# A change to a kernel

A Trainium2 kernel in raw Bass. Each change is traced through the code before it is run; then its result is given, and at the end why.

## The inputs

From the reference program:

~~~python
D_MODEL = 1024
BATCH = 1
SEQ = 128
DEPTH = 1
DEC_BATCH = 1
DEC_SEQ = 1024
PAST_LEN = 256
GRID_W = 64
MIX_WIDTH = D_MODEL
HG_WIDTH = MIX_WIDTH // 2
HG_HEAD_DIM = 128
HG_HEADS = HG_WIDTH // HG_HEAD_DIM
ATT_WIDTH = MIX_WIDTH - HG_WIDTH
HEAD_DIM = 64
N_HEADS = ATT_WIDTH // HEAD_DIM
N_KV_HEADS = 2
KV_WIDTH = N_KV_HEADS * HEAD_DIM
IN_WIDTH = 5 * HG_WIDTH + ATT_WIDTH + 2 * KV_WIDTH
D_FF = 128 * ((8 * D_MODEL // 3 + 127) // 128)
CHUNK = 16
Q_BLOCK = 128
ROPE_THETA = 10000.0
N_MOD = 9
ALPHA = (2.0 * DEPTH) ** 0.25
BETA = (8.0 * DEPTH) ** -0.25
LN_EPS = 1e-6
RMS_EPS = 1e-6
f32 = jnp.float32
kernel_name = "hymba_hgrn2_gqa_macaron_deepnorm_prefix_dit_step"
_drawn_inputs = setup_inputs
def setup_inputs(seed: int = 0) -> dict:
    key = jax.random.key(seed)
    ks = jax.random.split(key, 24)
    nrm = lambda k, shape, scale: scale * jax.random.normal(k, shape, f32)
    d = D_MODEL
    col_scale = jnp.ones((IN_WIDTH,), f32)
    col_scale = col_scale.at[HG_WIDTH:2 * HG_WIDTH].set(BETA).at[IN_WIDTH - KV_WIDTH:].set(BETA)
    return {
        "x_prompt": nrm(ks[0], (BATCH, SEQ, d), 1.0),
        "x_sample": nrm(ks[1], (DEC_BATCH, DEC_SEQ, d), 1.0),
        "cache_k": nrm(ks[2], (DEC_BATCH, DEPTH, PAST_LEN, N_KV_HEADS, HEAD_DIM), 1.0),
        "cache_v": nrm(ks[3], (DEC_BATCH, DEPTH, PAST_LEN, N_KV_HEADS, HEAD_DIM), 0.5),
        "state_hgrn_fwd": nrm(ks[4], (DEC_BATCH, DEPTH, HG_HEADS, HG_HEAD_DIM, HG_HEAD_DIM), 0.5),
        "state_hgrn_bwd": nrm(ks[5], (DEC_BATCH, DEPTH, HG_HEADS, HG_HEAD_DIM, HG_HEAD_DIM), 0.5),
        "c": nrm(ks[6], (DEC_BATCH, d), 1.0),
        "c_ctx": nrm(ks[7], (d,), 1.0),
        "w_mod": nrm(ks[8], (DEPTH, d, N_MOD * d), 0.5 * d ** -0.5),
        "b_mod": nrm(ks[9], (DEPTH, N_MOD * d), 0.02),
        "w_ffn1_in": nrm(ks[10], (DEPTH, d, 2 * D_FF), BETA * d ** -0.5),
        "w_ffn1_out": nrm(ks[11], (DEPTH, D_FF, d), BETA * D_FF ** -0.5),
        "w_ffn2_in": nrm(ks[12], (DEPTH, d, 2 * D_FF), BETA * d ** -0.5),
        "w_ffn2_out": nrm(ks[13], (DEPTH, D_FF, d), BETA * D_FF ** -0.5),
        "w_in": nrm(ks[14], (DEPTH, d, IN_WIDTH), d ** -0.5) * col_scale,
        "w_out": nrm(ks[15], (DEPTH, MIX_WIDTH, d), BETA * MIX_WIDTH ** -0.5),
        "q_norm_g": 1.0 + nrm(ks[16], (DEPTH, HEAD_DIM), 0.05),
        "k_norm_g": 1.0 + nrm(ks[17], (DEPTH, HEAD_DIM), 0.05),
        "hg_norm_g": 1.0 + nrm(ks[18], (DEPTH, HG_WIDTH), 0.05),
        "lb_logits_fwd": nrm(ks[19], (DEPTH + 1, HG_WIDTH), 0.5),
        "lb_logits_bwd": nrm(ks[20], (DEPTH + 1, HG_WIDTH), 0.5),
        "ln_g": 1.0 + nrm(ks[21], (DEPTH, 3, d), 0.05),
        "ln_b": nrm(ks[22], (DEPTH, 3, d), 0.02),
    }
def setup_inputs(seed=0):
    import zlib
    import numpy as np
    out = dict(_drawn_inputs(seed))
    spreads = {}
    factors = {'cache_k': 8.0,
     'cache_v': 8.0,
     'state_hgrn_fwd': 8.0,
     'state_hgrn_bwd': 8.0,
     'w_ffn1_in': 3.286,
     'w_ffn1_out': 3.288,
     'w_ffn2_in': 3.384,
     'w_ffn2_out': 3.376,
     'q_norm_g': 8.0,
     'hg_norm_g': 8.0}
    for name, (base, spread) in spreads.items():
        noise = np.random.default_rng([zlib.crc32(name.encode()), seed]).standard_normal(out[name].shape)
        drawn = base * np.exp(spread * noise) if base else spread * noise
        out[name] = __import__('jax').numpy.asarray(drawn.astype(out[name].dtype))
    for name, factor in factors.items():
        out[name] = (out[name] * factor).astype(out[name].dtype)
    return out
~~~

## The kernel

This version passes the check below. Parts that the changes do not touch are left out, as marked.

~~~python
from contextlib import ExitStack
import numpy as np
import concourse.bass as bass
from concourse import mybir
ALU = mybir.AluOpType
ACT = mybir.ActivationFunctionType
F32 = mybir.dt.float32
F16 = mybir.dt.float16
F32R = mybir.dt.float32r
I32 = mybir.dt.int32
AX_X = mybir.AxisListType.X
P = 128
D = 1024
KT = D // P
N_LAT, N_CTX = 1024, 128
TOK = N_LAT + N_CTX
NT = TOK // P
CTX_T = N_LAT // P
CH = 384
NCH = TOK // CH
TPC = CH // P
FF = 2816
NB = FF // P
GB = 2
NG = NB // GB
HGW = 512
HGH = 4
NH, NKV, DH = 8, 2, 64
# ... lines 29 to 31 left out
GRID_W = 64
N_MOD = 9
ALPHA = 2.0 ** 0.25
EPS = 1e-6
# ... lines 36 to 38 left out
SCAN = 32
# ... lines 40 to 47 left out
    def __init__(self, nc, base):
        self.nc, self.at = nc, base
# ... lines 50 to 55 left out
class Chain:
    def __init__(self, eng, sem):
        self.eng, self.sem, self.n = eng, sem, 0
    def __call__(self, ins):
        self.n += 1
        ins.then_inc(self.sem, 1)
        self.eng.wait_ge(self.sem, self.n)
class LoopChain(Chain):
    def begin(self, i, per, before=0):
# ... lines 65 to 71 left out
def power_of_two(nc, link, bound, q, s):
    link(nc.vector.tensor_scalar(q.bitcast(I32), bound.bitcast(I32), EXPONENT, None, ALU.bitwise_and))
    link(nc.vector.tensor_scalar(q, q, TINY, FULL, ALU.max, ALU.mult))
    link(nc.vector.reciprocal(s, q))
def spread_max(nc, K, out, column):
    return nc.tensor.matmul(out, column.broadcast_to([P, P]), K.ident[:], start=True, stop=True)
def largest(nc, out, x):
    return nc.vector.tensor_reduce(out, x, AX_X, ALU.max, apply_absolute_value=True)
class Feed:
    def __init__(self, K, ctx, nc, tag, src, tmp, banks, scale_i, shift_i, chunks=((0, 3), (3, 6), (6, 9))):
        self.K, self.nc, self.src, self.tmp, self.banks = K, nc, src, tmp, banks
        self.scale_i, self.shift_i, self.chunks = scale_i, shift_i, chunks
        sem = lambda n: K.semaphore(f"{tag}_{n}")
        self.turned, self.affine, self.hi, self.lo = sem("turned"), sem("affine"), sem("feed_hi"), sem("feed_lo")
# ... lines 86 to 99 left out
        K, nc, nb = self.K, self.nc, len(self.banks)
# ... lines 101 to 114 left out
    def scale(self, act, chunks=None):
# ... lines 116 to 118 left out
        K, nc = self.K, self.nc
# ... lines 120 to 127 left out
class Norm:
    def __init__(self, K, ctx, nc, tag, place, ln_i, gate_i, res_src, out_dst, gB, bB, xo, before=None):
        self.K, self.nc, self.ln_i, self.gate_i = K, nc, ln_i, gate_i
        self.res_src, self.out_dst, self.gB, self.bB, self.xo = res_src, out_dst, gB, bB, xo
        sem = lambda n: K.semaphore(f"{tag}_{n}")
        self.gate = place(f"{tag}_gate_rows", [P, 2, D])
        self.xs = place(f"{tag}_residual", [P, D])
        self.before = before
        if before is not None:
            self.gR, self.bR = place(f"{tag}_residual_ln_g", [P, D]), place(f"{tag}_residual_ln_b", [P, D])
        self.st = place(f"{tag}_stats", [P, 2, 6])
        self.mv = place(f"{tag}_meanvar", [P, NT, 2])
        self.rs = place(f"{tag}_rstd", [P, NT])
        self.half = place(f"{tag}_minus_half", [P, 1])
        self.gates, self.rows = sem("gate_rows_loaded"), sem("ln_rows_loaded")
        self.res, self.res_used = sem("residual_loaded"), sem("residual_used")
        self.chain, self.bn, self.rstd, self.z = sem("norm_chain"), sem("bn_done"), sem("rstd_done"), sem("z_done")
        self.pool_chain, self.xo_done, self.stored = sem("pool_chain"), sem("xo_done"), sem("x_stored")
    def load(self, sp, affine_free):
        K = self.K
# ... lines 148 to 165 left out
    def start(self, dve):
        self.link = Chain(dve, self.chain)
        if self.before is not None:
            dve.wait_ge(self.gates, 64)
            for rows in (self.gR, self.bR):
                self.link(self.nc.vector.tensor_scalar(rows[:], rows[:], ALPHA, None, ALU.mult))
    def sums(self, dve, t, Y, src=None, freed=None, inv=None):
# ... lines 173 to 198 left out
    def unit(self, dve, t, Y):
        dve.wait_ge(self.bn, t + 1)
        dve.wait_ge(self.rstd, t + 1)
        nc = self.nc
        nc.vector.tensor_scalar(Y[:, t, :], Y[:, t, :], self.mv[:, t, 0:1], self.rs[:, t:t + 1],
                                ALU.subtract, ALU.mult).then_inc(self.z, 1)
        if t == 0:
            dve.wait_ge(self.rows, 32)
        else:
            dve.wait_ge(self.stored, 16 * t)
        dve.wait_ge(self.z, t + 1)
        self.link(nc.vector.tensor_tensor(self.xo, Y[:, t, :], self.gB, ALU.mult))
        nc.vector.tensor_tensor(self.xo, self.xo, self.bB, ALU.add).then_inc(self.xo_done, 1)
    def pool(self, gp):
        nc = self.nc
        link = Chain(gp, self.pool_chain)
        link(nc.gpsimd.memset(self.half[:], -0.5))
        def rstd(t):
            gp.wait_ge(self.bn, t + 1)
            link(nc.gpsimd.tensor_scalar(self.rs[:, t:t + 1], self.mv[:, t, 1:2], EPS, None, ALU.add))
            nc.gpsimd.tensor_tensor(self.rs[:, t:t + 1], self.rs[:, t:t + 1], self.half[:], ALU.pow).then_inc(self.rstd, 1)
        for t in range(NT):
            rstd(t)
class Modulation:
    ROWS = (2, 5, 8)
    ORDER = (2, 3, 4, 6, 7, 5, 8)
    STEPS = 2 * KT
    picks = 10
    def __init__(self, K, nc, place, banks):
        self.K, self.nc = K, nc
        sem = lambda n: K.semaphore(f"mod_{n}")
# ... lines 230 to 232 left out
        self.row = place("gate_row", [4, 512])
# ... lines 234 to 246 left out
        self.w_used, self.chain, self.mod_ok, self.x_in = (sem(n) for n in ("w_used", "chain", "mod_ok", "x_in"))
# ... lines 248 to 250 left out
        self.summed, self.row_copied, self.row_out, self.late_read, self.late_ok = (
            sem(n) for n in ("summed", "row_copied", "rows_stored", "late_columns_read", "late_scaled"))
        self.w_mod = K.w_mod[0].rearrange("(k p) n -> p k n", p=P)
    def load_parameters(self, sp):
        K, rows1, rows2 = self.K, self.rows1, self.rows2
# ... lines 256 to 293 left out
        nc, K = self.nc, self.K
        link = Chain(gp, self.picked)
# ... lines 296 to 305 left out
        nc, K = self.nc, self.K
# ... lines 307 to 326 left out
    def sum_up(self, pe, n):
# ... lines 328 to 330 left out
        if m in self.ROWS:
            half = int(m == 5)
# ... lines 333 to 335 left out
        else:
            at = 16 * (3, 4, 6, 7).index(m)
# ... lines 338 to 347 left out
        K = self.K
# ... lines 349 to 356 left out
    def group(self, i):
        return self.K.mod[:, i * KT:(i + 1) * KT, :]
# ... lines 359 to 361 left out
        nc, K = self.nc, self.K
        self.link = link = Chain(dve, self.chain)
# ... lines 364 to 372 left out
        nc, K, link, bounds = self.nc, self.K, self.link, self.bounds
# ... lines 374 to 385 left out
    def step(self, dve, n):
# ... lines 387 to 389 left out
        load = 4 * g + k // 2
# ... lines 391 to 408 left out
        nc, K, M, link, bounds, ncol = self.nc, self.K, self.K.mod, self.link, self.bounds, self.ncol
# ... lines 410 to 435 left out
        nc, K, link, bounds = self.nc, self.K, self.link, self.bounds
# ... lines 437 to 443 left out
class Projections:
    CHUNKS = ((0, 1), (1, 3), (3, 6), (6, 9))
    W, NP, NH10 = 256, 3, NH + NKV
    def __init__(self, K, nc, place, banks, ring_at, odd_at, out_at):
        self.K, self.nc = K, nc
        W, NP, NH10 = self.W, self.NP, self.NH10
        sem = lambda n: K.semaphore(f"qkv_{n}")
# ... lines 451 to 455 left out
        self.part = [fixed(f"ffn1_gated_{i}", [P, D], out_at + 4096 * i) for i in range(2)]
# ... lines 457 to 460 left out
        self.gate = place("ffn1_gate_rows", [P, 2, D])
        self.rmax, self.wmax, self.wq, self.ws, self.winv = (
            place(f"qkv_w_{n}", [P, NP]) for n in ("row_max", "max", "unit", "scale", "inverse"))
        self.st, self.mv, self.rs = place("ffn1_stats", [P, 2, 6]), place("ffn1_meanvar", [P, NT, 2]), place("ffn1_rstd", [P, NT])
        self.ss, self.half = place("qkv_square_sums", [P, NT, NH10]), place("minus_half", [P, NH10])
# ... lines 466 to 468 left out
        self.raw_in, self.w_max, self.w_spread, self.w_scale, self.w_hi, self.w_lo = (
            sem(n) for n in ("w_loaded", "w_max", "w_max_spread", "w_scaled", "w_hi", "w_lo"))
        self.gates, self.res, self.res_used = sem("gates_loaded"), [sem("residual_even"), sem("residual_odd")], sem("residual_used")
        self.chain, self.bn, self.rstd, self.z, self.stored = (
            sem(n) for n in ("chain", "bn_done", "norm_rstd", "z_done", "z_stored"))
        self.acc, self.left, self.consts, self.squared, self.summed, self.qk_rstd, self.roped, self.pchain, self.cached = (
            sem(n) for n in ("accumulated", "left_psum", "consts", "squared", "summed", "rstd", "roped", "pool_chain", "cache_stored"))
# ... lines 476 to 493 left out
    def store(self, sp, old_h_read):
        K = self.K
# ... lines 496 to 513 left out
        nc, K, feed, W = self.nc, self.K, self.feed, self.W
# ... lines 515 to 572 left out
        nc, K, W, feed = self.nc, self.K, self.W, self.feed
# ... lines 574 to 616 left out
        nc, link = self.nc, self.link
# ... lines 618 to 626 left out
    def start(self, dve):
        self.link = Chain(dve, self.chain)
    def bracket(self, dve, t):
        nc, Y = self.nc, self.K.Y
        if t == 0:
            dve.wait_ge(self.gates, 32)
        dve.wait_ge(self.res[t % 2], 16 * (t // 2 + 1))
        self.link(nc.vector.tensor_tensor(Y[:, t, :], Y[:, t, :], self.gate[:, int(t == CTX_T), :], ALU.mult))
        nc.vector.scalar_tensor_tensor(Y[:, t, :], self.xs[t % 2][:], ALPHA, Y[:, t, :], ALU.mult, ALU.add).then_inc(self.res_used, 1)
    def vector(self, dve, py, hq, y_ready, y_added, done):
        nc, K, Y, feed, link, NH10 = self.nc, self.K, self.K.Y, self.feed, self.link, self.NH10
        def gated(t):
            part, v = self.part[t % 2], int(t == CTX_T)
            for half in range(2):
                m, cols = 2 * t + half, slice(half * 512, (half + 1) * 512)
# ... lines 642 to 652 left out
        def unit(t):
            dve.wait_ge(self.bn, t + 1)
            dve.wait_ge(self.rstd, t + 1)
            nc.vector.tensor_scalar(Y[:, t, :], Y[:, t, :], self.mv[:, t, 0:1], self.rs[:, t:t + 1],
                                    ALU.subtract, ALU.mult).then_inc(self.z, 1)
# ... lines 658 to 660 left out
        def turned(t):
# ... lines 662 to 669 left out
            A, B = self.ra[:].rearrange("p (h d) -> p h d", d=DH), self.rb[:].rearrange("p (h c s e) -> p h c s e", h=NH10, c=2, s=2)
# ... lines 671 to 731 left out
    def pool(self, gp):
        nc = self.nc
        link = Chain(gp, self.pchain)
        link(nc.gpsimd.memset(self.half[:], -0.5))
        def norm_root(t):
            gp.wait_ge(self.bn, t + 1)
            link(nc.gpsimd.tensor_scalar(self.rs[:, t:t + 1], self.mv[:, t, 1:2], EPS, None, ALU.add))
            nc.gpsimd.tensor_tensor(self.rs[:, t:t + 1], self.rs[:, t:t + 1], self.half[:, 0:1], ALU.pow).then_inc(self.rstd, 1)
        def qk_root(t):
            gp.wait_ge(self.summed, t + 1)
            link(nc.gpsimd.tensor_scalar(self.ss[:, t, :], self.ss[:, t, :], 1.0 / DH, EPS, ALU.mult, ALU.add))
            nc.gpsimd.tensor_tensor(self.ss[:, t, :], self.ss[:, t, :], self.half[:], ALU.pow).then_inc(self.qk_rstd, 1)
        for t in range(5):
            norm_root(t)
        qk_root(0)
        norm_root(5)
        qk_root(1)
        norm_root(6)
        norm_root(7)
# ... lines 751 to 769 stand in the diff
        sa = [place(f"{tag}_silu_{i}", [P, CH]) for i in range(2)]
        rmax, wmax, wq, ws, winv = (place(f"{tag}_win_{n}", [P, 2]) for n in ("row_max", "max", "unit", "scale", "inverse"))
        omax, oq, os_ = (place(f"{tag}_wout_{n}", [P, GB]) for n in ("max", "unit", "scale"))
        hmax = place(f"{tag}_h_max", [P, GB, NCH])
# ... lines 774 to 786 stand in the diff
        w_max, w_spread, w_scale, in_hi, in_lo = (sem(n) for n in ("win_max", "win_max_spread", "win_scaled", "win_hi", "win_lo"))
        out_in = [sem("wout_loaded_even"), sem("wout_loaded_odd")]
        o_scale, out_hi, out_lo = sem("wout_scaled"), sem("wout_hi"), sem("wout_lo")
        au, silu, hprod, h_hi, h_lo = sem("au_ready"), sem("silu_done"), sem("h_done"), sem("h_hi"), sem("h_lo")
        h_max, h_spread, h_scale = sem("h_max"), sem("h_max_spread"), sem("h_scaled")
        y_ready, y_added, chain = sem("y_ready"), sem("y_added"), sem("chain")
# ... lines 793 to 795 left out
        UPG = GB * NCH
        HPG = 2 * NT
        @block.sync
        def _(sp):
            def load_in(blk, par):
                for s in range(2):
                    sp.dma_start(wraw[par][:, s], wi_v[:, s, :, bass.ds(blk * P, P)]).then_inc(raw_in[par], 16)
            def load_out(blk, par):
                sp.dma_start(oraw[par][:], wo_v[:, bass.ds(blk, 1), :]).then_inc(out_in[par], 16)
            def group(i):
                sp.wait_ge(in_lo, i * GB + 2)
                load_in(i * GB + 3, 1)
                sp.wait_ge(in_lo, i * GB + 3)
                load_in(i * GB + 4, 0)
                sp.wait_ge(out_lo, i * GB + GB)
                for b in range(GB):
                    load_out(i * GB + (GB + b), b)
# ... lines 813 to 816 left out
            def first_group(i):
                done = Modulation.STEPS * (i - 1)
# ... lines 819 to 835 left out
                sp.wait_ge(out_lo, i * GB + GB)
# ... lines 837 to 850 left out
            sp.wait_ge(in_lo, 1)
            load_in(2, 0)
            if mod:
                mod.load_base(sp, 0)
                mod.loaded = 0
                late(0)
                for i in range(NG - 2):
# ... lines 858 to 863 stand in the diff
            load_in(NB - 1, 1)
            sp.wait_ge(out_lo, NB - GB)
            for b in range(GB):
                load_out(NB - GB + b, b)
            if mod:
                sp.wait_ge(mod.row_out, 96)
                qkv.load_gates(sp)
# ... lines 871 to 886 stand in the diff
                        if piece is not None and k % 2 == 0:
                            piece(half * KT // 2 + k // 2)
                        for w, a in PASSES:
                            last = nc.tensor.matmul(bank[:, 0:CH], win[b][w][:, half, k, :],
                                                    K.A[a][:, k, c * CH:(c + 1) * CH],
                                                    start=(n == 0), stop=(n == 3 * KT - 1))
                            n += 1
                last.then_inc(au, 1)
            def spread_win(blk, par):
# ... lines 896 to 904 stand in the diff
                for t in range(NT):
                    down_tile(i, t, bank_free)
            def down_tile(i, t, bank_free=None):
                pe.wait_ge(h_lo, i * UPG + GB * (t // TPC + 1))
                for half in range(2):
# ... lines 910 to 912 left out
                    pe.wait_ge(y_added, i * HPG + m + 1)
                    n = 0
                    for b in range(GB):
                        for a, w in PASSES:
                            last = nc.tensor.matmul(py[m % 3], h[a][:, b, t * P:(t + 1) * P],
                                                    wout[w][:, b, half * 512:(half + 1) * 512],
# ... lines 919 to 940 stand in the diff
            def opening_group():
                for k in range(KT):
                    mod.feed.turn_piece(pe, 0, k)
                for c in range(NCH):
                    pe.wait_ge(mod.feed.lo, KT * (c + 1))
# ... lines 946 to 948 left out
                pe.wait_ge(w_scale, 2)
# ... lines 950 to 952 left out
            def first_group(i):
# ... lines 954 to 965 left out
                if 2 <= i <= 8:
                    if mod.ORDER[i - 2] in mod.ROWS:
                        row = mod.ROWS.index(mod.ORDER[i - 2])
                        bank_free = lambda: pe.wait_ge(mod.row_copied, row + 1)
                        pe.wait_ge(y_added, (i - 1) * HPG + 3)
# ... lines 971 to 975 left out
                if i == 9:
                    pe.wait_ge(y_added, (i - 1) * HPG + 3)
                    qkv.spread(pe)
                    bank_free = lambda: pe.wait_ge(qkv.w_scale, 1)
# ... lines 980 to 982 left out
            if mod:
                mod.first_products(pe, spread_first)
                mod.first_spread(pe)
                opening_group()
                for i in range(1, NG):
                    first_group(i)
            else:
                spread_first()
# ... lines 991 to 1003 stand in the diff
                act.wait_ge(w_scale, blk + 1)
                nc.scalar.activation(win[par][0][:], wraw[par][:], ACT.Copy, scale=ws[:, par:par + 1]).then_inc(in_hi, 1)
            def wout_hi(i):
                act.wait_ge(o_scale, i + 1)
                for b in range(GB):
                    nc.scalar.activation(wout[0][:, b, :], oraw[b][:], ACT.Copy, scale=os_[:, b:b + 1]).then_inc(out_hi, 1)
            def hidden_hi(i, par):
                act.wait_ge(h_scale, i + 1)
                for c in range(NCH):
# ... lines 1013 to 1021 stand in the diff
            def group(i, par, first=False, last=False, row=None, weights=False):
                gate(i, 0, 0)
                if not first:
                    hidden_hi(i - 1, 1 - par)
                win_hi(i * GB + 1, 1)
# ... lines 1027 to 1029 left out
                    mod.copy_row(act, row)
                if weights:
                    qkv.weights_hi(act)
                if not last:
                    win_hi(i * GB + 2, 0)
                gate(i, 1, 0)
# ... lines 1036 to 1041 stand in the diff
                mod.feed.scale(act, (2,))
                win_hi(1, 1)
                gate(0, 0, 1)
                gate(0, 0, 2)
                win_hi(2, 0)
                gate(0, 1, 0)
# ... lines 1048 to 1050 left out
            if mod:
# ... lines 1052 to 1055 left out
                for i in range(1, NG):
                    m = mod.ORDER[i - 2] if 2 <= i <= 8 else None
                    group(i, i % 2, last=i == NG - 1, row=mod.ROWS.index(m) if m in mod.ROWS else None, weights=i == 9)
            else:
                win_hi(0, 0)
                group(0, 0, first=True)
                group(1, 1)
# ... lines 1063 to 1071 stand in the diff
            dve.sem_inc(hprod, 2)
            dve.sem_inc(y_added, 3)
            link = LoopChain(dve, chain)
            def win_max(blk, par, n):
                dve.wait_ge(raw_in[par], n * 32 + 32)
                largest(nc, rmax[:, par:par + 1], wraw[par][:].rearrange("p s k n -> p (s k n)")).then_inc(w_max, 1)
# ... lines 1078 to 1081 left out
            def win_scale(blk, par):
                win_power(blk, par)
                nc.vector.tensor_tensor(winv[:, par:par + 1], wq[:, par:par + 1], K.unit_a[:, unit_i:unit_i + 1],
                                        ALU.mult).then_inc(w_scale, 1)
                dve.wait_ge(w_scale, blk + 1)
            def win_lo(blk, par):
                dve.wait_ge(in_hi, blk + 1)
                nc.vector.scalar_tensor_tensor(win[par][1][:], wraw[par][:], ws[:, par:par + 1], win[par][0][:],
                                               ALU.mult, ALU.subtract).then_inc(in_lo, 1)
            def wout_scale(i):
                for b in range(GB):
                    dve.wait_ge(out_in[b], i * 16 + 16)
                    link(largest(nc, omax[:, b:b + 1], oraw[b][:]))
                link(nc.vector.tensor_scalar(oq[:].bitcast(I32), omax[:].bitcast(I32), EXPONENT, None, ALU.bitwise_and))
                link(nc.vector.tensor_scalar(oq[:], oq[:], TINY, FULL, ALU.max, ALU.mult))
                nc.vector.reciprocal(os_[:], oq[:]).then_inc(o_scale, 1)
            def wout_lo(i):
                dve.wait_ge(o_scale, i + 1)
                for b in range(GB):
# ... lines 1101 to 1109 stand in the diff
                                               ALU.mult, ALU.mult).then_inc(hprod, 1)
                dve.wait_ge(hprod, u + 3)
                link(largest(nc, hmax[:, b, c:c + 1], dst))
            def hidden_max(i):
                link(nc.vector.tensor_reduce(hrow[:], hmax[:], AX_X, ALU.max))
                link(nc.vector.tensor_tensor(hrow[:], hrow[:], oq[:], ALU.mult))
                nc.vector.tensor_reduce(htop[:], hrow[:], AX_X, ALU.max).then_inc(h_max, 1)
            def hidden_scale(i, last=False):
                dve.wait_ge(h_spread, i + 1)
                if not last:
                    dve.wait_ge(w_spread, i * GB + (GB + 2))
                link(nc.vector.tensor_reduce(hall[:], h_all, AX_X, ALU.max))
                power_of_two(nc, link, hall[:], hq[:], hs[:])
                nc.vector.tensor_scalar(hfac[:], oq[:], hs[:], None, ALU.mult).then_inc(h_scale, 1)
                dve.wait_ge(h_scale, i + 1)
            def hidden_lo(i, par):
                for c in range(NCH):
                    for b in range(GB):
                        at = slice(c * CH, (c + 1) * CH)
                        dve.wait_ge(h_hi, i * UPG + (c * GB + b + 1))
                        nc.vector.scalar_tensor_tensor(h[1][:, b, at], hf[par][:, b, at], hfac[:, b:b + 1], h[0][:, b, at],
                                                       ALU.mult, ALU.subtract).then_inc(h_lo, 1)
            def add(i, t, fresh=False):
                for half in range(2):
                    m = 2 * t + half
                    dst = Y[:, t, half * 512:(half + 1) * 512]
                    dve.wait_ge(y_ready, i * HPG + m + 1)
                    if fresh:
                        ins = nc.vector.tensor_scalar(dst, py[m % 3], hq[:], None, ALU.mult)
                    else:
                        ins = nc.vector.scalar_tensor_tensor(dst, py[m % 3], hq[:], dst, ALU.mult, ALU.add)
                    ins.then_inc(y_added, 1)
# ... lines 1142 to 1144 left out
            def group(i, par, n, first=False, fresh=False, last=False, at=None, late=None, brackets=False):
# ... lines 1146 to 1191 left out
                if brackets:
                    dve.wait_ge(y_added, i * HPG + 3)
# ... lines 1194 to 1197 left out
                    win_max(i * GB + 3, 1, n + 1)
                if more:
                    steps(at + 11, at + 13)
                if brackets:
                    qkv.bracket(dve, 6)
# ... lines 1203 to 1208 stand in the diff
                win_max(0, 0, 0)
                win_power(0, 0)
                dve.sem_inc(w_scale, 1)
                win_lo(0, 0)
                mod.first_columns(dve)
# ... lines 1214 to 1239 left out
            else:
# ... lines 1241 to 1250 left out
                with dve.Fori(2, NG - 1, 2) as i:
                    link.begin(i, per, link.at - per)
                    group(i, 0, i)
                    link.end()
                    link.begin(i + 1, per, link.at - per)
# ... lines 1256 to 1282 stand in the diff
        sem = lambda n: K.semaphore(f"att_{n}")
        NKT = 2 + NT
        LATK = 2 + CTX_T
        SC = DH ** -0.5
        NPT = 6
        NU = NT * NKV
# ... lines 1289 to 1304 left out
        cache_in, q_twice, v_hi, v_lo, turned, hi, lo, rows = (
# ... lines 1306 to 1317 left out
        first = [sum(tiles[:u]) for u in range(NU + 1)]
# ... lines 1319 to 1332 left out
        def _(sp):
# ... lines 1334 to 1339 left out
        def _(pe):
# ... lines 1341 to 1467 left out
        def _(act):
# ... lines 1469 to 1487 left out
            def exponents(u, s):
# ... lines 1489 to 1493 left out
                nc.scalar.activation(pr[u % 2][s][:, 0:tiles[u] * P], score_view(u, s), ACT.Exp, bias=low[:, u % 2, s:s + 1],
                                     scale=-1.0, accum_out=rsum[:, u % 2, s:s + 1]).then_inc(ex, 1)
# ... lines 1496 to 1543 left out
        def _(dve):
# ... lines 1545 to 1628 left out
        def _(gp):
# ... lines 1630 to 1652 left out
def hgrn_phase(nc, K, place, banks):
    with ExitStack() as ctx:
        sem = lambda n: K.semaphore(f"scan_{n}")
# ... lines 1656 to 1664 left out
        B = [[place(f"scan_buf_{d}_{i}", [P, TOK]) for i in range(4)] for d in range(2)]
        nb = place("scan_norm", [P, TOK])
        S = place("states", [P, NSC, P])
# ... lines 1668 to 1681 left out
        (logf, sums, sums_e, dev, e_dev, factors) = (
            sem(n) for n in ("logf", "sums", "sums_exp", "deviation", "deviation_exp", "factors"))
# ... lines 1684 to 1686 left out
        stored, chain, pchain = sem("states_stored"), sem("chain"), sem("pool_chain")
        first_max, w_turned = K.wide[3][:, 0:5 * P], sem("first_w_max_spread")
        w_max, w_stored, w_spread, w_scale = sem("w_max"), sem("w_max_stored"), sem("w_max_loaded"), sem("w_scaled")
# ... lines 1690 to 1724 left out
        def _(sp):
# ... lines 1726 to 1732 left out
            def load(n, b):
                sp.wait_ge(w_lo, split_at[n - 1, b] + 1)
                sp.dma_start(raw[:, b], wv[:, :, COLS[b] + n * P:COLS[b] + (n + 1) * P]).then_inc(raw_in, 16)
            def spread_max(n, late):
                done = 2 * (n - 1) + late
                a, b = (4, 5) if late else (0, 4)
                sp.wait_ge(w_max, done + 1)
                if done:
                    sp.wait_ge(w_spread, 16 * done)
                flat = K.spread[a:b, :].rearrange("j p -> (j p)")
                sp.dma_start(flat.rearrange("(p j) -> p j", j=b - a), rmax[:, a:b]).then_inc(w_stored, 16)
                sp.wait_ge(w_stored, 16 * (done + 1))
                sp.dma_start(spread[:, a * P:b * P], flat.unsqueeze(0).broadcast_to([P, (b - a) * P])).then_inc(w_spread, 16)
# ... lines 1746 to 1769 left out
        def _(gp):
# ... lines 1771 to 1788 left out
            for h in range(HGH):
# ... lines 1790 to 1792 left out
                for t0, t1 in ((0, 4), (4, NT)):
                    for c in range(CPT):
                        rows = slice(c * SCAN, (c + 1) * SCAN)
# ... lines 1796 to 1798 left out
        def _(pe):
# ... lines 1800 to 1839 left out
            def weights(h, d, r):
                _, Bq, Bi, Bd = B[d]
# ... lines 1842 to 1856 left out
            def outputs(h, d, r):
                _, Bq, Bi, Bd = B[d]
# ... lines 1859 to 1991 left out
            def root(h):
                if h < 0:
                    return
                act.wait_ge(left, ring_at[h, "norm", NCH - 1] + 4)
                nc.scalar.activation(nb[:], nb[:], ACT.Exp, scale=-0.5).then_inc(rs_s, 1)
# ... lines 1997 to 2222 left out
def mix_out_phase(nc, K, place, banks):
    with ExitStack() as ctx:
        sem = lambda n: K.semaphore(f"mixout_{n}")
        Y = K.Y
# ... lines 2227 to 2229 left out
        otop, oall, oq, os_ = (place(f"mixout_o_{n}", [P, 1]) for n in ("top", "all_max", "unit", "scale"))
        tmp = [place(f"mixout_tmp_{i}", [P, CH]) for i in range(2)]
        gB, bB, xo = (place(f"mixout_{n}", [P, D]) for n in ("ln_g_rows", "ln_b_rows", "x_row"))
        norm = Norm(K, ctx, nc, "mixout", place, 1, 5, K.x1_rows, K.x2_rows, gB[:], bB[:], xo[:], before=0)
        feed = Feed(K, ctx, nc, "mixout", Y, tmp, banks[0:4], 7, 6)
        py = K.wide[2:4]
        raw_in = sem("w_loaded")
        o_max, o_spread, o_scale, w_scale, chain = (
            sem(n) for n in ("o_max", "o_max_spread", "o_scaled", "w_scaled", "chain"))
        w_hi, w_lo, o_hi, o_lo, y_ready, y_taken = (sem(n) for n in ("w_hi", "w_lo", "o_hi", "o_lo", "y_ready", "y_taken"))
# ... lines 2240 to 2316 left out
    half = DH // 2
    inv = 10000.0 ** (-np.arange(0, half, 2, dtype=np.float32) / half)
    n = np.arange(N_LAT)
    row = (n // GRID_W).astype(np.float32)[:, None] * inv
# ... lines 2321 to 2326 left out
    def semaphore(self, name):
        self.held.append(self.nc.alloc_semaphore(name))
        return self.held[-1]
# ... lines 2330 to 2334 left out
    K.nc, K.held = nc, []
    place = Plan(nc, (nc.sbuf_base + 63) // 64 * 64)
    K.ident = place("ident", [P, P])
    K.mod = place("mod_cols", [P, 72, 2])
    K.cols = place("param_cols", [P, C_END])
    K.lbd = place("lb_logit_difference", [P, 2, HGH])
    K.unit_a = place("act_units", [P, 8])
    K.A = [place("act_hi", [P, KT, TOK], F16), place("act_lo", [P, KT, TOK], F16)]
    K.o_at = place.at
# ... lines 2344 to 2403 left out
~~~

## The check

Each version is built for the chip and then run in the instruction-level simulator with its race detector on. The run must end, and the outputs must be finite and agree with the reference within bounds. A version can fail by a data race, a semaphore race, a deadlock, NaN or inf, wrong values, a read of memory that it has not written, or a refusal by the build. The simulator fills memory that was never written with NaN and refuses most reads of bytes that still belong to an earlier tile. The race detector takes semaphore waits and drains, with what follows from them, as order. Queue order serves between TensorE's matmuls and transposes, except in the row-tile case below; on another engine it does not order a compute instruction's write after an earlier compute instruction's read, whatever the distance. It also counts as data races, when nothing orders them, two engines on one PSUM bank and 32-partition quadrant, reads included; two matmuls from different row tiles of one tiling mode into one bank and quadrant; and two Pool instructions in which different Q7 cores both read or both write the same 16 partitions, the cores being counted from each operand's start partition. A wait on an engine's compute instruction covers its earlier compute instructions. Most reads of SBUF or PSUM bytes last written under another tensor's name are refused, padding included.

## Change 1, to the kernel above

~~~diff
--- before.py
+++ after.py
@@ -751,19 +751,97 @@
         norm_root(8)
         for t in range(2, NT):
             qk_root(t)
+class Ending:
+    def __init__(self, K, nc, tag, place, ln_i, gate_i, res_src, out_dst):
+        self.K, self.nc, self.ln_i, self.gate_i, self.res_src, self.out_dst = K, nc, ln_i, gate_i, res_src, out_dst
+        sem = lambda n: K.semaphore(f"{tag}_{n}")
+        self.gate, self.res = place(f"{tag}_gate_rows", [P, 2, D]), place(f"{tag}_residual", [P, NT, D])
+        self.gB, self.bB = place(f"{tag}_ln_g_rows", [P, D]), place(f"{tag}_ln_b_rows", [P, D])
+        self.part = [place(f"{tag}_gated_{i}", [P, D]) for i in range(2)]
+        self.st, self.mv, self.rs = place(f"{tag}_stats", [P, 2, 6]), place(f"{tag}_meanvar", [P, NT, 2]), place(f"{tag}_rstd", [P, NT])
+        self.half = place(f"{tag}_minus_half", [P, 1])
+        self.top, self.all, self.q, self.s = (place(f"{tag}_chunk_{n}", [P, NCH]) for n in ("top", "all_max", "unit", "scale"))
+        self.fac, self.row = place(f"{tag}_chunk_factor", [P, NCH, GB]), place(f"{tag}_chunk_row_max", [P, GB])
+        self.rows, self.chain, self.pchain, self.bracketed = sem("rows_loaded"), sem("end_chain"), sem("end_pool_chain"), sem("bracketed")
+        self.summed, self.bn, self.rstd, self.centred, self.unit, self.row_done, self.stored = (
+            sem(n) for n in ("summed", "bn_done", "rstd_done", "centred", "unit_rows", "rows_done", "rows_stored"))
+    def load(self, sp):
+        K = self.K
+        for v in range(2):
+            sp.dma_start(self.gate[:, v, :], K.mod_rows[v:v + 1, self.gate_i * D:(self.gate_i + 1) * D]
+                         .broadcast_to([P, D])).then_inc(self.rows, 16)
+        sp.dma_start(self.gB[:], K.ln_g[self.ln_i:self.ln_i + 1, :].broadcast_to([P, D])).then_inc(self.rows, 16)
+        sp.dma_start(self.bB[:], K.ln_b[self.ln_i:self.ln_i + 1, :].broadcast_to([P, D])).then_inc(self.rows, 16)
+        for t in range(NT):
+            sp.dma_start(self.res[:, t, :], self.res_src(t)).then_inc(self.rows, 16)
+    def store(self, sp):
+        for t in range(NT):
+            sp.wait_ge(self.row_done, t + 1)
+            sp.dma_start(self.out_dst(t), self.K.Y[:, t, :]).then_inc(self.stored, 16)
+        sp.wait_ge(self.stored, 16 * NT)
+    def pool(self, gp, y_added, summed_before):
+        nc, Y = self.nc, self.K.Y
+        link = Chain(gp, self.pchain)
+        link(nc.gpsimd.memset(self.half[:], -0.5))
+        gp.wait_ge(self.rows, 16 * (NT + 4))
+        for t in range(NT):
+            link(nc.gpsimd.tensor_scalar(self.res[:, t, :], self.res[:, t, :], ALPHA, None, ALU.mult))
+        def bracket(t):
+            gp.wait_ge(y_added, summed_before + 2 * t + 2)
+            link(nc.gpsimd.tensor_tensor(Y[:, t, :], Y[:, t, :], self.gate[:, int(t == CTX_T), :], ALU.mult))
+            nc.gpsimd.tensor_tensor(Y[:, t, :], Y[:, t, :], self.res[:, t, :], ALU.add).then_inc(self.bracketed, 1)
+        def root(t):
+            gp.wait_ge(self.bn, t + 1)
+            link(nc.gpsimd.tensor_scalar(self.rs[:, t:t + 1], self.mv[:, t, 1:2], EPS, None, ALU.add))
+            nc.gpsimd.tensor_tensor(self.rs[:, t:t + 1], self.rs[:, t:t + 1], self.half[:], ALU.pow).then_inc(self.rstd, 1)
+        def shift(t):
+            gp.wait_ge(self.unit, t + 1)
+            nc.gpsimd.tensor_tensor(Y[:, t, :], Y[:, t, :], self.bB[:], ALU.add).then_inc(self.row_done, 1)
+        for t in range(NT):
+            bracket(t)
+        for t in range(NT):
+            root(t)
+            if t:
+                shift(t - 1)
+    def start(self, dve):
+        self.link = Chain(dve, self.chain)
+        dve.wait_ge(self.rows, 16 * (NT + 4))
+    def tile(self, dve, t, py, y_ready, y_added, done):
+        nc, Y, link, part, c = self.nc, self.K.Y, self.link, self.part[t % 2], t // TPC
+        for half in range(2):
+            m, cols = 2 * t + half, slice(half * 512, (half + 1) * 512)
+            dve.wait_ge(y_ready, done + m + 1)
+            nc.vector.scalar_tensor_tensor(part[:, cols], py[m % 3], self.q[:, c:c + 1], self.gate[:, int(t == CTX_T), cols],
+                                           ALU.mult, ALU.mult).then_inc(y_added, 1)
+        dve.wait_ge(y_added, done + 2 * t + 5)
+        dve.wait_ge(self.bracketed, t + 1)
+        nc.vector.tensor_tensor(Y[:, t, :], Y[:, t, :], part[:], ALU.add).then_inc(self.summed, 1)
+        dve.wait_ge(self.summed, t + 1)
+        if t:
+            dve.wait_ge(self.bn, t)
+        for h in range(2):
+            link(nc.vector.bn_stats(self.st[:, h, :], Y[:, t, h * 512:(h + 1) * 512]))
+        nc.vector.bn_aggr(self.mv[:, t, :], self.st[:]).then_inc(self.bn, 1)
+        dve.wait_ge(self.bn, t + 1)
+        nc.vector.scalar_tensor_tensor(Y[:, t, :], Y[:, t, :], self.mv[:, t, 0:1], self.gB[:], ALU.subtract, ALU.mult).then_inc(self.centred, 1)
+    def unit_rows(self, act, t):
+        act.wait_ge(self.centred, t + 1)
+        act.wait_ge(self.rstd, t + 1)
+        self.nc.scalar.activation(self.K.Y[:, t, :], self.K.Y[:, t, :], ACT.Copy, scale=self.rs[:, t:t + 1]).then_inc(self.unit, 1)
+    def last_row(self, dve):
+        t, Y = NT - 1, self.K.Y
+        dve.wait_ge(self.centred, NT)
+        dve.wait_ge(self.rstd, NT)
+        self.nc.vector.scalar_tensor_tensor(Y[:, t, :], Y[:, t, :], self.rs[:, t:t + 1], self.bB[:], ALU.mult, ALU.add).then_inc(self.row_done, 1)
 def ffn_phase(nc, K, place, banks, tag, w_in, w_out, res_src, out_dst, gate_i, ln_i, unit_i, first=False):
     with ExitStack() as ctx:
         sem = lambda n: K.semaphore(f"{tag}_{n}")
         Y = K.Y
         win = [[place(f"{tag}_win_{s}_{x}", [P, 2, KT, P], F16) for x in ("hi", "lo")] for s in range(2)]
-        raw_at = place.at
         wraw = [place(f"{tag}_win_raw_{s}", [P, 2, KT, P]) for s in range(2)]
-        gB = nc.alloc_sbuf_tensor_at(f"{tag}_ln_g_rows", [P, D], F32, offset=raw_at)
-        bB = nc.alloc_sbuf_tensor_at(f"{tag}_ln_b_rows", [P, D], F32, offset=raw_at + 4 * D)
         wout = [place(f"{tag}_wout_{x}", [P, GB, D], F16) for x in ("hi", "lo")]
         out_at = place.at
         oraw = [place(f"{tag}_wout_raw_{s}", [P, D]) for s in range(GB)]
-        xo = nc.alloc_sbuf_tensor_at(f"{tag}_x_row", [P, D], F32, offset=out_at)
         hf = [place(f"{tag}_h_{x}", [P, GB, TOK]) for x in ("even", "odd")]
         odd_at = place.at - 4 * GB * TOK
         h = [place(f"{tag}_h_{x}", [P, GB, TOK], F16) for x in ("hi", "lo")]
@@ -774,13 +852,13 @@
         hrow = place(f"{tag}_h_row_max", [P, GB])
         htop, hall, hq, hs = (place(f"{tag}_h_{n}", [P, 1]) for n in ("top", "all_max", "unit", "scale"))
         hfac = place(f"{tag}_h_factor", [P, GB])
-        mod = qkv = norm = None
+        mod = qkv = end = None
         if first:
             mod = Modulation(K, nc, place, banks)
             place.at = max(place.at, mod.ring_at + 49152)
             qkv = Projections(K, nc, place, banks, mod.ring_at, odd_at, out_at)
         else:
-            norm = Norm(K, ctx, nc, tag, place, ln_i, gate_i, res_src, out_dst, gB[:], bB[:], xo[:])
+            end = Ending(K, nc, tag, place, ln_i, gate_i, res_src, out_dst)
         pa, pu, py = banks[0:2], banks[2:4], banks[4:7]
         h_all, w_all = banks[7][:, 0:P], [banks[7][:, P:2 * P], banks[7][:, 2 * P:3 * P]]
         raw_in = [sem("win_loaded_even"), sem("win_loaded_odd")]
@@ -858,6 +936,7 @@
                     first_group(i)
             else:
                 group(0)
+                end.load(sp)
                 with sp.Fori(1, NG - 2, 1) as i:
                     group(i)
             sp.wait_ge(in_lo, NB - 2)
@@ -871,16 +950,16 @@
                 qkv.load_residuals(sp)
                 qkv.store(sp, lambda: sp.wait_ge(h_lo, (NG - 1) * UPG))
             else:
-                norm.load(sp, lambda: sp.wait_ge(in_lo, NB))
+                end.store(sp)
         @block.tensor
         def _(pe):
-            def up(i, b, c, piece=None):
+            def up(i, b, c, piece=None, n=None):
                 blk = i * GB + b
-                u = i * UPG + (b * NCH + c)
+                s = (b * NCH + c if n is None else n) % 2
+                u = i * UPG + (b * NCH + c if n is None else n)
                 if c == 0:
                     pe.wait_ge(in_lo, blk + 1)
                 pe.wait_ge(hprod, u + 1)
-                s = (b * NCH + c) % 2
                 for half, bank in ((0, pa[s]), (1, pu[s])):
                     n = 0
                     for k in range(KT):
@@ -896,9 +975,9 @@
                 pe.wait_ge(w_max, blk + 1)
                 pe.wait_ge(w_scale, blk)
                 spread_max(nc, K, w_all[par], rmax[:, par:par + 1]).then_inc(w_spread, 1)
-            def spread_h(i, last=False):
+            def spread_h(i):
                 pe.wait_ge(h_max, i + 1)
-                pe.wait_ge(w_scale, i * GB + (GB if last else GB + 1))
+                pe.wait_ge(w_scale, min(i * GB + GB + 1, NB) if mod else i * GB + (GB + 1))
                 spread_max(nc, K, h_all, htop[:]).then_inc(h_spread, 1)
             def down(i, bank_free=None):
                 pe.wait_ge(out_lo, i * GB + GB)
@@ -919,22 +998,46 @@
                                                     start=(n == 0), stop=(n == 3 * GB - 1))
                             n += 1
                     last.then_inc(y_ready, 1)
-            def group(i, first=False, last=False):
+            def group(i, first=False):
                 up(i, 0, 0)
                 if not first:
                     spread_h(i - 1)
                 spread_win(i * GB + 1, 1)
                 up(i, 0, 1)
                 up(i, 0, 2)
-                if not last:
-                    if not first:
-                        pe.wait_ge(h_scale, i)
-                    pe.wait_ge(w_scale, i * GB + 2)
-                    spread_win(i * GB + 2, 0)
+                if not first:
+                    pe.wait_ge(h_scale, i)
+                pe.wait_ge(w_scale, i * GB + 2)
+                spread_win(i * GB + 2, 0)
                 if not first:
                     down(i - 1)
                 for c in range(NCH):
                     up(i, 1, c)
+            def spread_chunk(c):
+                pe.wait_ge(h_max, NG + c)
+                pe.wait_ge(h_scale, NG - 1 + c)
+                pe.wait_ge(w_scale, NB)
+                spread_max(nc, K, h_all, end.top[:, c:c + 1]).then_inc(h_spread, 1)
+            def last_group(i):
+                up(i, 0, 0, n=0)
+                spread_h(i - 1)
+                spread_win(i * GB + 1, 1)
+                up(i, 0, 1, n=1)
+                down(i - 1)
+                up(i, 1, 0, n=2)
+                up(i, 1, 1, lambda k: spread_chunk(0) if k == 4 else None, n=3)
+                pe.wait_ge(out_lo, NB)
+                for t in (0, 1):
+                    down_tile(i, t)
+                spread_chunk(1)
+                down_tile(i, 2)
+                up(i, 0, 2, n=4)
+                down_tile(i, 3)
+                up(i, 1, 2, n=5)
+                down_tile(i, 4)
+                spread_chunk(2)
+                for t in (5, 6, 7, 8):
+                    down_tile(i, t)
             def spread_first():
                 pe.wait_ge(w_max, 1)
                 spread_max(nc, K, w_all[0], rmax[:, 0:1]).then_inc(w_spread, 1)
@@ -991,13 +1094,11 @@
                 group(0, first=True)
                 with pe.Fori(1, NG - 1, 1) as i:
                     group(i)
-                group(NG - 1, last=True)
-            spread_h(NG - 1, last=True)
+                last_group(NG - 1)
             if mod:
+                spread_h(NG - 1)
                 pe.wait_ge(out_lo, NB)
                 qkv.tensor(pe, lambda t: down_tile(NG - 1, t))
-            else:
-                down(NG - 1)
         @block.scalar
         def _(act):
             def win_hi(blk, par):
@@ -1013,9 +1114,9 @@
                     for b in range(GB):
                         nc.scalar.activation(h[0][:, b, c * CH:(c + 1) * CH], hf[par][:, b, c * CH:(c + 1) * CH], ACT.Copy,
                                              scale=hfac[:, b:b + 1]).then_inc(h_hi, 1)
-            def gate(i, b, c):
-                u = i * UPG + (b * NCH + c)
-                s = (b * NCH + c) % 2
+            def gate(i, b, c, n=None):
+                s = (b * NCH + c if n is None else n) % 2
+                u = i * UPG + (b * NCH + c if n is None else n)
                 act.wait_ge(au, u + 1)
                 act.wait_ge(hprod, u + 1)
                 nc.scalar.activation(sa[s][:], pa[s][:, 0:CH], ACT.Silu, scale=winv[:, b:b + 1]).then_inc(silu, 1)
@@ -1036,6 +1137,29 @@
                 wout_hi(i)
                 gate(i, 1, 1)
                 gate(i, 1, 2)
+            def chunk_hi(c):
+                act.wait_ge(h_scale, NG + c)
+                for b in range(GB):
+                    nc.scalar.activation(h[0][:, b, c * CH:(c + 1) * CH], hf[0][:, b, c * CH:(c + 1) * CH], ACT.Copy,
+                                         scale=end.fac[:, c, b:b + 1]).then_inc(h_hi, 1)
+            def last_group(i):
+                gate(i, 0, 0, n=0)
+                hidden_hi(i - 1, 1)
+                win_hi(i * GB + 1, 1)
+                gate(i, 0, 1, n=1)
+                wout_hi(i)
+                gate(i, 1, 0, n=2)
+                chunk_hi(0)
+                gate(i, 1, 1, n=3)
+                chunk_hi(1)
+                end.unit_rows(act, 0)
+                gate(i, 0, 2, n=4)
+                end.unit_rows(act, 1)
+                end.unit_rows(act, 2)
+                gate(i, 1, 2, n=5)
+                chunk_hi(2)
+                for t in range(3, NT - 1):
+                    end.unit_rows(act, t)
             def opening_group():
                 mod.feed.scale(act, (0, 1))
                 gate(0, 0, 0)
@@ -1063,9 +1187,9 @@
                 with act.Fori(2, NG - 1, 2) as i:
                     group(i, 0)
                     group(i + 1, 1)
-                group(NG - 1, 0, last=True)
-            hidden_hi(NG - 1, 0)
+                last_group(NG - 1)
             if mod:
+                hidden_hi(NG - 1, 0)
                 qkv.scalar(act)
         @block.vector
         def _(dve):
@@ -1101,9 +1225,9 @@
                     dve.wait_ge(out_hi, i * GB + (b + 1))
                     nc.vector.scalar_tensor_tensor(wout[1][:, b, :], oraw[b][:], os_[:, b:b + 1], wout[0][:, b, :],
                                                    ALU.mult, ALU.subtract).then_inc(out_lo, 1)
-            def product(i, par, b, c):
-                u = i * UPG + (b * NCH + c)
-                s = (b * NCH + c) % 2
+            def product(i, par, b, c, n=None):
+                s = (b * NCH + c if n is None else n) % 2
+                u = i * UPG + (b * NCH + c if n is None else n)
                 dst = hf[par][:, b, c * CH:(c + 1) * CH]
                 dve.wait_ge(silu, u + 1)
                 nc.vector.scalar_tensor_tensor(dst, pu[s][:, 0:CH], winv[:, b:b + 1], sa[s][:],
@@ -1203,6 +1327,56 @@
                     qkv.bracket(dve, 7)
                 product(i, par, 1, 2)
                 hidden_max(i)
+            def chunk_max(c):
+                link(nc.vector.tensor_tensor(end.row[:], hmax[:, :, c], oq[:], ALU.mult))
+                nc.vector.tensor_reduce(end.top[:, c:c + 1], end.row[:], AX_X, ALU.max).then_inc(h_max, 1)
+                dve.wait_ge(h_max, NG + c)
+            def chunk_scale(c):
+                dve.wait_ge(h_spread, NG + c)
+                link(nc.vector.tensor_reduce(end.all[:, c:c + 1], h_all, AX_X, ALU.max))
+                power_of_two(nc, link, end.all[:, c:c + 1], end.q[:, c:c + 1], end.s[:, c:c + 1])
+                nc.vector.tensor_scalar(end.fac[:, c, :], oq[:], end.s[:, c:c + 1], None, ALU.mult).then_inc(h_scale, 1)
+                dve.wait_ge(h_scale, NG + c)
+            def chunk_lo(i, c):
+                for b in range(GB):
+                    at = slice(c * CH, (c + 1) * CH)
+                    dve.wait_ge(h_hi, i * UPG + (c * GB + b + 1))
+                    nc.vector.scalar_tensor_tensor(h[1][:, b, at], hf[0][:, b, at], end.fac[:, c, b:b + 1], h[0][:, b, at],
+                                                   ALU.mult, ALU.subtract).then_inc(h_lo, 1)
+            def last_group(i):
+                tile = lambda t: end.tile(dve, t, py, y_ready, y_added, i * HPG)
+                dve.wait_ge(h_lo, i * UPG - UPG)
+                product(i, 0, 0, 0, n=0)
+                hidden_scale(i - 1, last=True)
+                win_scale(i * GB + 1, 1)
+                hidden_lo(i - 1, 1)
+                win_lo(i * GB + 1, 1)
+                product(i, 0, 0, 1, n=1)
+                for t in range(NT):
+                    add(i - 1, t)
+                wout_scale(i)
+                product(i, 0, 1, 0, n=2)
+                chunk_max(0)
+                wout_lo(i)
+                chunk_scale(0)
+                chunk_lo(i, 0)
+                product(i, 0, 1, 1, n=3)
+                chunk_max(1)
+                end.start(dve)
+                tile(0)
+                chunk_scale(1)
+                chunk_lo(i, 1)
+                tile(1)
+                tile(2)
+                product(i, 0, 0, 2, n=4)
+                tile(3)
+                product(i, 0, 1, 2, n=5)
+                chunk_max(2)
+                chunk_scale(2)
+                chunk_lo(i, 2)
+                for t in range(4, NT):
+                    tile(t)
+                end.last_row(dve)
             def opening_group():
                 mod.columns(dve)
                 mod.x_max(dve)
@@ -1256,27 +1430,18 @@
                     group(i + 1, 1, i + 1)
                     link.end()
                 link.begin(NG - 1, per, link.at - per)
-                group(NG - 1, 0, NG - 1, last=True)
-            hidden_scale(NG - 1, last=True)
-            hidden_lo(NG - 1, 0)
+                last_group(NG - 1)
             if mod:
+                hidden_scale(NG - 1, last=True)
+                hidden_lo(NG - 1, 0)
                 qkv.vector(dve, py, hq[:], y_ready, y_added, (NG - 1) * HPG)
-            else:
-                norm.start(dve)
-                for t in range(NT + 1):
-                    if t < NT:
-                        add(NG - 1, t)
-                        dve.wait_ge(y_added, (NG - 1) * HPG + 2 * t + 5)
-                        norm.sums(dve, t, Y)
-                    if t >= 1:
-                        norm.unit(dve, t - 1, Y)
         @block.gpsimd
         def _(gp):
             if mod:
                 mod.constants(gp)
                 qkv.pool(gp)
             else:
-                norm.pool(gp)
+                end.pool(gp, y_added, 3 + (NG - 2) * HPG)
 def attention_phase(nc, K, place, banks):
     HPK = NH // NKV
     with ExitStack() as ctx:
~~~

### Trace

1. Hunks in order.
- `Norm` gives way in this phase to a new class `Ending`. It has gate rows, nine residual rows, ln rows, two `part` buffers, per-chunk scales, and the semaphores `rows`, `bracketed`, `summed`, `bn`, `rstd`, `centred`, `unit`, `row_done`, `stored`.
- The overlays `gB`, `bB`, `xo` on raw weights go away.
- SP: `end.load(sp)` after `group(0)`, and `end.store(sp)` at the end.
- PE: `up` takes an order number `n`. `spread_h` changes its w_scale count, and `spread_chunk` and `last_group` are new.
- ACT: `gate` takes `n`; `chunk_hi` and `last_group` are new.
- DVE: `product` takes `n`; `chunk_max`, `chunk_scale`, `chunk_lo` and `last_group` are new.
- Pool: `end.pool` with base `3 + (NG - 2) * HPG`.

2. Constants: NB=22, NG=11, UPG=6, HPG=18. The last group is i=10, with blocks 20 and 21. Banks 0-1 are `pa`, 2-3 `pu`, 4-6 `py`. Bank 7 holds `h_all` and both `w_all`, so all three share one bank on all quadrants.

3. Is there space? Printed FFN buffers: win 16384, wraw 16384, wout 8192, oraw 8192, hf 18432, h 9216, sa 3072, in all 79872 bytes. `Ending` adds 8192+36864+8192+8192 = 61440 plus small columns. The FFN1 phase holds the same 79872 plus a 49152-byte ring, 8192 of gate rows and more in lines left out. The total cannot be formed, because the places of `Y`, `ring_at` and the other overlays are left out. No refusal is shown.

4. Ring of `pa`/`pu`/`sa` under the new order n = 0..5, pairs (0,0),(0,1),(1,0),(1,1),(0,2),(1,2). `up` waits `hprod >= u+1` against a base of 2, so product u-2 is complete and slot n%2 is free. `gate` and `product` use the same n in the same order. For n=4, u=64, the wait of 65 means 63 products, through u=62. This closes.

5. Do the `y_added` counts agree? The base is 3, and the adds of groups 0..8 bring it to 165. Pool waits `165 + 2t + 2`, which is exactly the two adds of (9, t). In the last group `tile` waits `180 + 2t + 5`: 3+180+2(t+1) = 185+2t, exact. `down_tile` waits 180+m+1, so m-2 halves are taken and `py[m % 3]` is free. All three hold.

6. Chunk counts. `h_max` has 10 from groups 0..9, and `chunk_max(0)` makes 11 = NG. `spread_chunk(0)` waits 11, `h_scale` 10 and `w_scale` 22. `h_spread` then becomes 11, which `chunk_scale(0)` awaits. `spread_chunk(0)` sits inside `up` as piece 4, that is half=1, k=0, before the first matmul into `pu[1]`, so no open group is cut. It writes bank 7, whose earlier `w_all` reads are closed by `w_scale >= NB` and whose `h_all` reads are closed by `h_scale`.

7. Deadlock? DVE `tile(0)` needs down_tile(0), which needs `h_lo >= 62` from `chunk_lo(10, 0)`, issued earlier. PE then does down_tile(1), whose m=3 needs one half of tile 0, and spread_chunk(1), whose `h_max >= 12` precedes `tile(0)`. ACT `unit_rows(0)` needs `rstd >= 1`, and Pool brackets wait only on group 9's adds. down_tile(3) m=7 needs 5 halves, given by tile(2). down_tile(4) m=9 needs 7, given by tile(3). Spread_chunk(2) follows down_tile(4), and DVE waits for it before tile(4). No cycle appears.

8. Bank 7 at the head of the last group. PE issues `spread_h(i - 1)` and then at once `spread_win(i * GB + 1, 1)`. The first writes `h_all` and the second `w_all[1]`. DVE calls `hidden_scale(i - 1, last=True)`. In that function the wait `if not last: dve.wait_ge(w_spread, i * GB + (GB + 2))` would, for argument 9, be w_spread >= 22, which is precisely the completion of spread_win(21). With `last=True` it is skipped. DVE then waits only `h_spread >= 10` and runs `tensor_reduce(hall[:], h_all, ...)` over bank 7. Can the spread_win(21) matmul overlap this read?

9. What holds spread_win(21) back? It waits `w_max >= 22` and `w_scale >= 21`. Block 21's `win_max(i * GB + 3, 1, n + 1)` runs on DVE in group i=9, and `last_group` contains no `win_max`. `w_scale >= 21` is already required by spread_h(9) itself: not mod, 9*2+3 = 21. Neither count comes from a DVE instruction after the read of `h_all`. So the matmul is not ordered after the read.

10. Is the read ordered after the matmul some other way? Before the read, DVE waits `h_lo`, `silu >= 61` from up(10,0,0), and `h_spread >= 10`. Each covers PE work at most up to spread_h(9) and none covers the following spread_win. `win_scale(21)` comes after the read in DVE program order. The Trainium skill's page "PSUM — Partial Sum Buffer" says that a TensorE write and a VectorE read on one bank and quadrant collide even at disjoint columns. This stands as a conflict.

11. Other orders. Tile(t): `bracketed` orders Pool's Y writes before the sum, `centred` orders DVE before ACT, and `unit` orders ACT before Pool's `shift`. `st` is reused after `bn >= t`. `part` is reused two tiles later, after `summed`. `half` is linked before use.

12. Does `row_done` have one kind of incrementer? `shift(0..7)` on Pool and `last_row` on DVE both increment it. `last_row` waits `rstd >= 9`, that is root(8), which Pool issues before shift(7). So row_done can reach 8 through seven shifts plus DVE's increment while row 7 is unshifted, and SP's wait for 8 then lets the store of row 7 go. This is a second fault, a semaphore one, met at the very end.

13. New operands: `scalar_tensor_tensor` in `tile` has one PSUM input and one SBUF input, and Pool touches only SBUF. ACT writes fp32 SBUF. These are legal.

14. Weighing: the bank 7 pair (PE spread_win(21) against the DVE reduce of `h_all`) has no ordering in either direction on any schedule, and comes at the head of the last group. The `row_done` ambiguity comes at the store of row 7, much later. No hang or refusal was found, the space total being unformed. The forecast is a data race on a PSUM bank.

Verdict before the run: it fails with a data race (chance of passing: 6 in 100).

### Result

The version failed with a data race.

~~~text
PsumBankConflict: PSUM bank conflict (core 0): DVE READ(psum) and the earlier PE WRITE(psum) both use PSUM bank 7, partitions 0-31, and nothing orders them: the earlier instruction is PE instruction #13979 and engine DVE is only synchronized with PE instructions through #13978.
Prior Instruction I-20718 :  PE Matmult wait:S[ffn2_win_scaled]>=21 out=[dt.float32@psum_set+3840:[[4096, 128], [1, 128]]] in=[dt.float32@ident_49_set:[[128, 128], [1, 128]], dt.float32@ffn2_win_row_max_19692_set+1:[[2, 128], [0, 128]]] start_tensor_calc=True stop_tensor_calc=True tile_size=(128, 128) tile_position=(0, 0)  update:S[ffn2_win_max_spread]++1
Current Instruction I-22306 : DVE TensorReduce wait:S[ffn2_h_max_spread]>=10 out=[dt.float32@ffn2_h_all_max_19703_set:[[1, 128], [1, 1]]] in=[dt.float32@psum_set+3584:[[4096, 128], [1, 128]]] op=AluOpType.max axis=AxisListType.X  update:S[ffn2_chain]++1
~~~

## Trying a fix

Steps 8 to 10 found it: PE #13979, `spread_win(21)` behind `w_scale >= 21`, meets DVE's `h_all` read, which knows PE only through #13978. Restoring `hidden_scale`'s `w_spread >= 22` wait orders them. Step 12's `row_done` slip is cured by counting `last_row` on DVE's own `centred`.

~~~diff
--- before.py
+++ after.py
@@ -777,5 +777,8 @@
     def store(self, sp):
         for t in range(NT):
-            sp.wait_ge(self.row_done, t + 1)
+            if t == NT - 1:
+                sp.wait_ge(self.centred, NT + 1)
+            else:
+                sp.wait_ge(self.row_done, t + 1)
             sp.dma_start(self.out_dst(t), self.K.Y[:, t, :]).then_inc(self.stored, 16)
         sp.wait_ge(self.stored, 16 * NT)
@@ -833,5 +836,5 @@
         dve.wait_ge(self.centred, NT)
         dve.wait_ge(self.rstd, NT)
-        self.nc.vector.scalar_tensor_tensor(Y[:, t, :], Y[:, t, :], self.rs[:, t:t + 1], self.bB[:], ALU.mult, ALU.add).then_inc(self.row_done, 1)
+        self.nc.vector.scalar_tensor_tensor(Y[:, t, :], Y[:, t, :], self.rs[:, t:t + 1], self.bB[:], ALU.mult, ALU.add).then_inc(self.centred, 1)
 def ffn_phase(nc, K, place, banks, tag, w_in, w_out, res_src, out_dst, gate_i, ln_i, unit_i, first=False):
     with ExitStack() as ctx:
@@ -1348,5 +1351,5 @@
                 dve.wait_ge(h_lo, i * UPG - UPG)
                 product(i, 0, 0, 0, n=0)
-                hidden_scale(i - 1, last=True)
+                hidden_scale(i - 1)
                 win_scale(i * GB + 1, 1)
                 hidden_lo(i - 1, 1)
~~~

`hidden_scale(9)` now waits for `w_spread >= 22`, which PE reaches directly after `spread_h(9)`; its inputs `w_max` 22 and `w_scale` 21 come from group 9, so no cycle forms. `row_done` is now incremented by Pool alone up to 8, and `centred` by DVE alone up to 10. The other chunk and tile counts close on paper. A fault resting on left-out lines or one hidden behind the first remains the risk, outweighed by the closed counts. Chance of passing: 84 in 100.

The patched version passed the check.

The run confirms both edits together: the bank 7 conflict is gone, and the outputs agree; the patched version was not run on a chip. The patch cures both faults. It makes the `h_all` reduce wait for block 21's spread, which is one of the two orders that the bank rule allows. The `row_done` edit was not tested alone. That `w_scale` 21 comes from group 9, as the forecast says, rests on left-out lines, so it is likely only.

## Why change 1 failed

The deciding rule is the check's, and it is also on the Trainium skill's page "PSUM — Partial Sum Buffer": two engines on one bank and quadrant collide, even at disjoint columns, with an error and mostly wrong read data. A chip would be exposed whenever the two overlap; not run there.

In the passing kernel, the printed call with `last=True` was for `NG - 1`, after `spread_h(NG - 1, last=True)`, with no later `spread_win`. How the old group ordered the read for group 9 is left out.

The trace in hindsight. Steps 8 to 10 decided it, and they hold. Step 1 says that `spread_h` changes its w_scale count; only the expression changes, since groups up to 9 still wait for `i * GB + 3` and group 10, with `mod`, still waits for 22. One statement in step 3 is a guess: "holds the same 79872 plus a 49152-byte ring". The code takes `max(place.at, mod.ring_at + 49152)` and `ring_at` is not printed, so the ring may overlap those buffers. Step 13 says that ACT writes fp32; that holds for `unit_rows`, while `chunk_hi` writes the F16 `h[0]`, which is in SBUF and equally legal. The passing run settles the space doubt and step 7's freedom from deadlock.

Step 12's second fault recounts: `shift(0)` to `shift(6)` give 7, the increment in `last_row` makes 8, and the store of row 7 can leave early. An increment that a wait does not count, and that can make up the count in place of a counted one, is safe only when ordered after the wait or after the counted increments; this one was ordered after neither. The failing run did not report it. The patched version does not have it: `row_done` is left to Pool, and the store of row 8 waits for `centred` at `NT + 1`, the tenth increment, all of them by DVE.

To carry over. When a call with a `last` flag is moved to an earlier group, check what else the flag skips: a wait it drops may be what keeps a following matmul into another column range of the same PSUM bank away from the read.
